# A change to a kernel

A Trainium2 kernel in Tile for eight cores. Each change is traced through the code before it is run; then its result is given, and at the end why.

## The inputs

From the reference program:

~~~python
D_MODEL = 1024
BATCH = 1
SEQ = 256
DEPTH = 2
D_FF = 2816
CHUNK = 128
A_GROUPS = 8
A_GROUP_DIM = 128
A_WIDTH = A_GROUPS * A_GROUP_DIM
B_HEAD_DIM = 64
B_WIDTH = D_MODEL
B_HEADS = B_WIDTH // B_HEAD_DIM
DECAY_LORA = 64
AAA_LORA = 64
MV_LORA = 32
GATE_WIDTH = 2 * D_MODEL
SHIFT_WIDTH_FIRST = 3 * B_WIDTH + DECAY_LORA + AAA_LORA
SHIFT_WIDTH_REST = SHIFT_WIDTH_FIRST + MV_LORA
IN_WIDTH_FIRST = GATE_WIDTH + 2 * A_WIDTH + SHIFT_WIDTH_FIRST
IN_WIDTH_REST = GATE_WIDTH + 2 * A_WIDTH + SHIFT_WIDTH_REST
NORM_EPS = 1e-6
LN_EPS = 1e-5
GN_EPS = 64e-5
kernel_name = "hybrid_gmlp_rwkv7_macaron"
_first_inputs = setup_float32
_narrow_inputs = setup_float32
~~~

The reference program's inputs, by name, type and shape, before any split over the cores:

~~~text
x: bfloat16 [1, 256, 1024]
w_in_first: bfloat16 [1024, 7296]
mu_first: bfloat16 [3200]
w_in_rest: bfloat16 [1, 1024, 7328]
mu_rest: bfloat16 [1, 3232]
rwkv_v0: bfloat16 [1, 1024]
rwkv_v2: bfloat16 [1, 32, 1024]
ffn1_norm: bfloat16 [2, 1024]
ffn1_w_gu: bfloat16 [2, 1024, 5632]
ffn1_w_down: bfloat16 [2, 2816, 1024]
mix_norm: bfloat16 [2, 1024]
sgu_ln_g: bfloat16 [2, 1024]
sgu_ln_b: bfloat16 [2, 1024]
sgu_w_s: bfloat16 [2, 8, 128, 128]
sgu_b_s: bfloat16 [2, 8, 128]
rwkv_w0: bfloat16 [2, 1024]
rwkv_w2: bfloat16 [2, 64, 1024]
rwkv_a0: bfloat16 [2, 1024]
rwkv_a2: bfloat16 [2, 64, 1024]
rwkv_k_k: bfloat16 [2, 1024]
rwkv_k_a: bfloat16 [2, 1024]
rwkv_r_k: bfloat16 [2, 16, 64]
rwkv_gn_g: bfloat16 [2, 1024]
rwkv_gn_b: bfloat16 [2, 1024]
w_proj_a: bfloat16 [2, 1024, 1024]
w_proj_b: bfloat16 [2, 1024, 1024]
w_out: bfloat16 [2, 1024, 1024]
ffn2_norm: bfloat16 [2, 1024]
ffn2_w_gu: bfloat16 [2, 1024, 5632]
ffn2_w_down: bfloat16 [2, 2816, 1024]
final_norm: bfloat16 [1024]
~~~

## The kernel

This version passes the check below.

~~~python
import math
from concourse import mybir
import concourse.bass as bass
BF = mybir.dt.bfloat16
F32 = mybir.dt.float32
ACT = mybir.ActivationFunctionType
ALU = mybir.AluOpType
AX = mybir.AxisListType
GROUPS = [list(range(8))]
ALL = ("core_a", "core_b", "hbm")
P = 128
EPS = 1e-6
C0 = math.sqrt(2.0 / math.pi)
CD = -0.5 * math.exp(-0.5)
def input_shard_spec():
    last = (None, ALL)
    return {
        "rwkv_v0": last,
        "rwkv_v2": (None, None, ALL),
        "ffn1_w_down": (None, ALL, None),
        "ffn2_w_down": (None, ALL, None),
        "sgu_ln_g": last,
        "sgu_ln_b": last,
        "sgu_w_s": (None, ALL, None, None),
        "sgu_b_s": (None, ALL, None),
        "rwkv_w0": last,
        "rwkv_w2": (None, None, ALL),
        "rwkv_a0": last,
        "rwkv_a2": (None, None, ALL),
        "rwkv_k_k": last,
        "rwkv_k_a": last,
        "rwkv_r_k": (None, ALL, None),
        "rwkv_gn_g": last,
        "rwkv_gn_b": last,
        "w_proj_a": (None, None, ALL),
        "w_proj_b": (None, None, ALL),
        "w_out": (None, ALL, None),
    }
V_W0, V_A0, V_V0, V_KK, V_KA = 0, 2, 4, 6, 8
V_GNG, V_GNB, V_LNG, V_LNB, V_RK = 10, 12, 14, 16, 18
V_MU = (20, 24)
V_MV = 28
NV = 29
V_NM, V_N2, V_N1 = 0, 2, 4
OFFS = {"r": 4096, "k": 5120, "v": 6144, "va": 3072, "u": 2048, "ga": 0, "gb": 1024}
def kernel(tc, ins, outs):
    from contextlib import ExitStack
    with ExitStack() as es:
        _body(es, tc, ins, outs)
def _body(es, tc, ins, outs):
    nc = tc.nc
    out = outs[0]
    pid = nc.sync.partition_id()
    pool = lambda name, bufs=1, **k: es.enter_context(tc.tile_pool(name=name, bufs=bufs, **k))
    cst = pool("cst")
    wts = pool("wts")
    rcv = pool("rcv")
    wkp = [pool("wka"), pool("wkb")]
    psp = [pool("psa", 4, space=bass.MemoryType.PSUM), pool("psb", 4, space=bass.MemoryType.PSUM)]
    def bank(h, shape, dt=F32):
        return psp[h].tile(shape, dt, name="bank")
    def sb(h, shape, dt, name, bufs=1):
        return wkp[h].tile(shape, dt, name=name, bufs=bufs)
    mm = nc.tensor.matmul
    act = nc.scalar.activation
    V = nc.vector
    sync = nc.sync
    adma = nc.scalar.dma_start
    sdma = sync.dma_start
    g = nc.gpsimd
    identf = cst.tile([P, P], F32, name="identf")
    V.memset(identf[:], 1.0)
    sel = lambda o, i, op, base, pat, cm, fill=0.0: g.affine_select(
        out=o, in_=i, compare_op=op, fill=fill, base=base, pattern=pat, channel_multiplier=cm)
    sel(identf[:], identf[:], ALU.is_equal, 0, [[-1, P]], 1)
    ident = cst.tile([P, P], BF, name="ident")
    V.tensor_copy(ident[:], identf[:])
    rowg = cst.tile([8, P], BF, name="rowg")
    adma(out=rowg[:], in_=ins["ffn1_norm"][0].rearrange("(k p) -> k p", k=8))
    xin = [cst.tile([P, 1024], BF, name=f"xin{h}") for h in range(2)]
    sdma(out=xin[0][:], in_=ins["x"][0, 0:P, :])
    adma(out=xin[1][:], in_=ins["x"][0, P:2 * P, :])
    W = {}
    ffw = []
    for i in range(3):
        t = {}
        for key in "gu":
            t[key] = wts.tile([P, 8, 384], BF, name=f"ff{key}{i}")
            V.memset(t[key][:, :, 352:384], 0.0)
        t["d"] = wts.tile([P, 3, 1024], BF, name=f"ffd{i}")
        ffw.append(t)
    chain = []
    def wdma(out, in_, throttle):
        i = sdma(out=out, in_=in_)
        if throttle and len(chain) >= 2:
            tc.add_manual_dep(i.ins, chain[-2].ins.name,
                              mybir.DependencyInfo(mybir.DependencyClass.Sync, mybir.DependencyReason.DATA))
        chain.append(i)
    def load_ffn(l, f, thr, slot):
        gu, dn = ins[f"{f}_w_gu"], ins[f"{f}_w_down"]
        t = ffw[slot]
        for key, base in (("g", 0), ("u", 2816)):
            src = gu[l, :, bass.ds(pid * 352 + base, 352)].rearrange("(k p) m -> p k m", p=P)
            n = 2 if thr else 4
            for q in range(0, 8, n):
                wdma(t[key][:, q:q + n, 0:352], src[:, q:q + n, :], thr)
        if thr:
            for q in range(2):
                wdma(t["d"][:, q, :], dn[l, q * P:(q + 1) * P, :], thr)
        else:
            wdma(t["d"][:, 0:2, :], dn[l, 0:2 * P, :].rearrange("(q p) m -> p q m", p=P), thr)
        wdma(t["d"][0:96, 2, :], dn[l, 256:352, :], thr)
        W[f, l] = t
    def load_in(l, thr, keys):
        src = ins["w_in_first"][:, :] if l == 0 else ins["w_in_rest"][0, :, :]
        nl = 128 if l == 0 else 160
        if ("in", l) not in W:
            pos = {"r": 0, "k": 128, "v": 256, "l": 384, "ga": 384 + nl, "gb": 512 + nl, "u": 640 + nl, "va": 768 + nl}
            W["in", l] = (wts.tile([P, 8, 896 + nl], BF, name="win"), pos)
        w, pos = W["in", l]
        for key in keys:
            if key == "l":
                wdma(w[:, :, 384:384 + nl], src[:, 7168:7168 + nl].rearrange("(k p) m -> p k m", p=P), thr)
            else:
                wdma(w[:, :, pos[key]:pos[key] + 128],
                     src[:, bass.ds(pid * 128 + OFFS[key], 128)].rearrange("(k p) m -> p k m", p=P), thr)
    def load_po(l, thr):
        pa = wts.tile([P, 2, 8, P], BF, name="wp")
        wdma(pa[:, 0], ins["w_proj_a"][l].rearrange("(k p) m -> p k m", p=P), thr)
        wdma(pa[:, 1], ins["w_proj_b"][l].rearrange("(k p) m -> p k m", p=P), thr)
        wo = wts.tile([P, 1024], BF, name="wo")
        wdma(wo[:], ins["w_out"][l], thr)
        W["p", l] = pa
        W["o", l] = wo
    load_ffn(0, "ffn1", False, 0)
    xsl = cst.tile([P, 2, P], BF, name="xsl")
    sdma(out=xsl[:], in_=ins["x"][0, :, bass.ds(pid * P, P)].rearrange("(h p) f -> p h f", p=P))
    rows = cst.tile([NV, P], BF, name="rows")
    V.memset(rows[:], 0.0)
    rowsn = cst.tile([6, P], BF, name="rowsn")
    for nm, r in (("mix_norm", V_NM), ("ffn2_norm", V_N2), ("ffn1_norm", V_N1)):
        sdma(out=rowsn[r:r + 2, :], in_=ins[nm][:, bass.ds(pid * P, P)])
    gfb = cst.tile([P, P], BF, name="gfb")
    load_in(0, True, ("l", "k", "r", "v"))
    for l in range(2):
        mu = ins["mu_first"][0:3200] if l == 0 else ins["mu_rest"][0, 0:3200]
        sdma(out=rows[V_MU[l]:V_MU[l] + 3, :],
             in_=mu[0:3072].rearrange("(j f) -> j f", j=3)[:, bass.ds(pid * P, P)])
    load_in(0, True, ("va", "u", "ga", "gb"))
    load_po(0, True)
    sdma(out=gfb[:], in_=ins["final_norm"][bass.ds(pid * P, P)].partition_broadcast(P))
    load_ffn(0, "ffn2", True, 1)
    load_ffn(1, "ffn1", True, 2)
    load_in(1, True, ("l", "k", "r", "v", "va", "u", "ga", "gb"))
    load_po(1, True)
    ones = cst.tile([P, P], BF, name="ones")
    V.memset(ones[:], 1.0)
    onesf = cst.tile([P, P], F32, name="onesf")
    V.memset(onesf[:], 1.0)
    m1 = cst.tile([P, 2, P], BF, name="m1")
    m2 = cst.tile([P, 3, P], BF, name="m2")
    V.memset(m1[:], -1.0)
    V.memset(m2[:], 1.0)
    V.memset(m2[:, 1, :], -1.0)
    sel(m1[:, 0, :], m1[:, 0, :], ALU.is_gt, 0, [[1, P]], -1)
    sel(m1[:, 1, :], m1[:, 1, :], ALU.is_gt, 0, [[-1, P]], 1)
    sel(m2[:, 0, :], m2[:, 0, :], ALU.is_gt, 0, [[1, P]], -1)
    sel(m2[:, 1, :], m2[:, 1, :], ALU.is_ge, 0, [[1, P]], -1)
    sel(m2[:, 2, :], m2[:, 2, :], ALU.is_ge, 0, [[1, P]], -1)
    low = cst.tile([P, P], BF, name="low")
    V.memset(low[:], 1.0)
    sel(low[:], low[:], ALU.is_ge, 0, [[-1, P]], 1)
    bd1 = cst.tile([P, P], BF, name="bd1")
    V.memset(bd1[:], 0.0)
    V.memset(bd1[0:64, 0:64], 1.0)
    V.memset(bd1[64:128, 64:128], 1.0)
    hsel = cst.tile([P, 2], BF, name="hsel")
    V.memset(hsel[:], 0.0)
    V.memset(hsel[0:64, 0:1], 1.0)
    V.memset(hsel[64:128, 1:2], 1.0)
    mhalf = cst.tile([P, 2], F32, name="mhalf")
    V.memset(mhalf[:], -0.5)
    ceps = cst.tile([P, 1], F32, name="ceps")
    V.memset(ceps[:], EPS / 8)
    def rsqrt(o, i, n=1):
        g.tensor_tensor(o, i, mhalf[:, 0:n], ALU.pow)
    wsl = cst.tile([P, 2, P], BF, name="wsl")
    bsbc = cst.tile([P, 2, P], BF, name="bsbc")
    w2p = [cst.tile([P, P], BF, name=f"w2p{l}") for l in range(2)]
    a2p = [cst.tile([P, P], BF, name=f"a2p{l}") for l in range(2)]
    v2 = cst.tile([32, P], BF, name="v2")
    for t in w2p + a2p:
        V.memset(t[:], 0.0)
    gdma = g.dma_start
    def load_small():
        for nm, r in (("rwkv_w0", V_W0), ("rwkv_a0", V_A0), ("rwkv_k_k", V_KK), ("rwkv_k_a", V_KA),
                      ("rwkv_gn_g", V_GNG), ("rwkv_gn_b", V_GNB)):
            gdma(out=rows[r:r + 2, :], in_=ins[nm][:, :])
        for nm, r in (("sgu_ln_g", V_LNG), ("sgu_ln_b", V_LNB)):
            gdma(out=rows[r:r + 2, :], in_=ins[nm][:, :])
        gdma(out=rows[V_RK:V_RK + 2, :], in_=ins["rwkv_r_k"].rearrange("l h d -> l (h d)"))
        gdma(out=rows[V_V0:V_V0 + 1, :], in_=ins["rwkv_v0"][:, :])
        for l in range(2):
            mu = ins["mu_first"][0:3200] if l == 0 else ins["mu_rest"][0, 0:3200]
            gdma(out=rows[V_MU[l] + 3:V_MU[l] + 4, :], in_=mu[3072:3200].rearrange("(o f) -> o f", o=1))
        gdma(out=rows[V_MV:V_MV + 1, 0:32], in_=ins["mu_rest"][0:1, 3200:3232])
        for l in range(2):
            gdma(out=w2p[l][0:64, :], in_=ins["rwkv_w2"][l])
            gdma(out=a2p[l][64:128, :], in_=ins["rwkv_a2"][l])
        gdma(out=wsl[:], in_=ins["sgu_w_s"].rearrange("l g t s -> t (l g) s"))
        gdma(out=bsbc[:], in_=ins["sgu_b_s"].rearrange("l g t -> (l g t)").partition_broadcast(P).rearrange("p (l t) -> p l t", l=2))
        gdma(out=v2[:], in_=ins["rwkv_v2"][0])
    col = lambda t, i: t[:, i:i + 1]
    T = {}
    def prep_norms():
        pt = bank(1, [P, 6], BF)
        nc.tensor.transpose(pt[:], rowsn[:], ident[:6, :6])
        nv = cst.tile([P, 6], F32, name="nv")
        V.tensor_copy(nv[:], pt[:])
        nh = cst.tile([P, 6], F32, name="nh")
        V.tensor_scalar(nh[:], nv[:], 0.5, None, ALU.mult)
        nq = cst.tile([P, 6], F32, name="nq")
        V.tensor_scalar(nq[:], nv[:], 0.25, None, ALU.mult)
        T.update(nv=nv, nh=nh, nq=nq)
    def prep_vectors():
        pt = bank(0, [P, NV], BF)
        nc.tensor.transpose(pt[:], rows[:], ident[:NV, :NV])
        vec = cst.tile([P, NV], F32, name="vec")
        V.tensor_copy(vec[:], pt[:])
        om = cst.tile([P, NV], F32, name="om")
        V.tensor_scalar(om[:], vec[:], -1.0, 1.0, ALU.mult, ALU.add)
        hv = cst.tile([P, NV], F32, name="hv")
        V.tensor_scalar(hv[:], vec[:], 0.5, None, ALU.mult)
        oka = cst.tile([P, 2], F32, name="oka")
        V.tensor_scalar(oka[:], hv[:, V_KA:V_KA + 2], -1.0, 1.0, ALU.mult, ALU.add)
        T.update(vec=vec, om=om, hv=hv, oka=oka)
    def prep_spatial():
        for l in range(2):
            V.tensor_mul(wsl[:, l, :], wsl[:, l, :], low[:])
            pw = bank(l, [P, P], BF)
            nc.tensor.transpose(pw[:], wsl[:, l, :], ident[:])
            t = cst.tile([P, P], BF, name=f"wsT{l}")
            V.tensor_copy(t[:], pw[:])
            pw2 = bank(l, [P, P])
            mm(pw2[:], lhsT=ones[:], rhs=t[:], start=True, stop=True)
            b = cst.tile([P, P], F32, name=f"sgb{l}")
            V.tensor_scalar(b[:], bsbc[:, l, :], 0.5, None, ALU.mult)
            V.scalar_tensor_tensor(b[:], pw2[:], col(T["hv"], V_LNB + l), b[:], ALU.mult, ALU.add)
            T["wsT", l] = t
            T["sgb", l] = b
    R = {}
    for h in range(2):
        for nm in ("x0", "x1", "x2", "p0", "p1", "p2", "ya", "yb"):
            R[nm, h] = rcv.tile([P, 8, P], BF, name=f"r{nm}{h}")
        for nm in ("t0", "t1", "t2"):
            R[nm, h] = rcv.tile([P, 8, 1], F32, name=f"r{nm}{h}")
        R["s", h] = rcv.tile([P, 8, 2], F32, name=f"rs{h}")
    NSEM = 2 * 24
    cc = es.enter_context(tc.collective(replica_groups=GROUPS, shared_outs=[t[:] for t in R.values()], sems=NSEM))
    free_sems = list(cc.sems)
    def send(dst, src, pat):
        s = free_sems.pop()
        cc.remote_dma_broadcast_einops(dst[:], src[:], remote_sem=s, **pat)
        cc.wait_inc(s, 16, acquire=[dst[:]])
    AG = dict(repeat="R p f -> S p R f")
    A2A = dict(rearrange="R p S f -> S p R f")
    vfirst = [cst.tile([P, P], BF, name=f"vfirst{h}") for h in range(2)]
    lsx = [cst.tile([P, P + 1], F32, name=f"lsx{h}") for h in range(2)]
    Q = [cst.tile([P, 5, P + 1], F32, name=f"q{h}") for h in range(2)]
    for h in range(2):
        V.memset(lsx[h][:, 0:1], 0.0)
    V.memset(Q[0][:, :, 0:1], 0.0)
    st = [dict(), dict()]
    def bcast(h, rs):
        pr = bank(h, [P, P])
        mm(pr[:], lhsT=rs[:].to_broadcast([P, P]), rhs=identf[:], start=True, stop=True)
        rsb = sb(h, [P, P], F32, "rsb")
        nc.scalar.copy(rsb[:], pr[:])
        return rsb
    def init(h):
        d = st[h]
        pT = bank(h, [P, 8, P], BF)
        for k in range(8):
            nc.tensor.transpose(pT[:, k, :], xin[h][:, k * P:(k + 1) * P], ident[:])
        hT = sb(h, [P, 8, P], BF, "part", 2)
        for q in (0, 4):
            V.tensor_mul(hT[:, q:q + 4], pT[:, q:q + 4], T["g8"][:, q:q + 4].unsqueeze(2).to_broadcast([P, 4, P]))
        sq0 = sb(h, [P, 8, P], BF, "part", 2)
        ss = sb(h, [P, 1], F32, "ss")
        act(sq0[:].rearrange("p k f -> p (k f)"), xin[h][:], ACT.Square, scale=1.0 / 32, accum_out=ss[:])
        V.tensor_scalar(ss[:], ss[:], EPS, None, ALU.add)
        rsqrt(ss[:], ss[:])
        d["rsc"] = ss
        d["xr"] = hT
    def init_x(h):
        d = st[h]
        px = bank(h, [P, P], BF)
        nc.tensor.transpose(px[:], xsl[:, h, :], ident[:])
        x = sb(h, [P, P], F32, "x", 2)
        V.tensor_copy(x[:], px[:])
        xg = sb(h, [P, P], F32, "xg")
        V.tensor_scalar(xg[:], x[:], col(T["nv"], V_NM), None, ALU.mult)
        d.update(x=x, xg=xg)
    def recv(h, n):
        d = st[h]
        ss = sb(h, [P, 1], F32, "ss")
        V.tensor_reduce(ss[:], R[f"t{n}", h][:].rearrange("p r o -> p (r o)"), AX.X, ALU.add)
        rs = sb(h, [P, 1], F32, "rs")
        rsqrt(rs[:], ss[:])
        d["rsc"] = rs
        d["xr"] = R[f"x{n}", h]
    def partials(h, make, dst):
        part = sb(h, [P, 8, P], BF, "part", 2)
        for a, b, eng in ((0, 4, nc.scalar.copy), (4, 6, V.tensor_copy), (6, 8, nc.scalar.copy)):
            pd = bank(h, [P, b - a, P])
            for m in range(a, b):
                make(pd[:, m - a, :], m)
            eng(part[:, a:b, :], pd[:])
            if a == 0:
                yield
        send(dst, part, A2A)
        yield
    def gather(h, n, scale, gi, gnext):
        d = st[h]
        rp = R[f"p{n}", h]
        pm = bank(h, [P, P])
        for r in range(8):
            mm(pm[:], lhsT=ident[:], rhs=rp[:, r, :], start=(r == 0), stop=(r == 7))
        gs = T["nq"] if scale == 0.25 else T["nh"]
        pl = sb(h, [P, P], BF, "pl")
        V.scalar_tensor_tensor(pl[:], pm[:], col(gs, gi), d["xg"][:], ALU.mult, ALU.add)
        send(R[f"x{n}", h], pl, AG)
        yield
        xn = sb(h, [P, P], F32, "x", 2)
        V.scalar_tensor_tensor(xn[:], pm[:], scale, d["x"][:], ALU.mult, ALU.add)
        sq = sb(h, [P, P], BF, "xsq")
        act(sq[:], xn[:], ACT.Square, scale=1.0 / 32)
        pss = bank(h, [P, 1])
        mm(pss[:], lhsT=sq[:], rhs=ones[:, 0:1], start=True, stop=True)
        tl = sb(h, [P, 1], F32, "tl1")
        act(tl[:], pss[:], ACT.Identity, bias=ceps[:])
        send(R[f"t{n}", h], tl, AG)
        d["x"] = xn
        if gnext is not None:
            xg = sb(h, [P, P], F32, "xg")
            V.tensor_scalar(xg[:], xn[:], col(T["nv"], gnext), None, ALU.mult)
            d["xg"] = xg
        else:
            px = bank(h, [P, P])
            nc.tensor.transpose(px[:], xn[:], identf[:])
            xt = sb(h, [P, P], F32, "xg")
            nc.scalar.copy(xt[:], px[:])
            d["xt"] = xt
        yield
    def ffn(h, l, f, n):
        d = st[h]
        w = W[f, l]
        xr = d["xr"]
        def proj(o, key, m):
            for k in range(8):
                mm(o, lhsT=w[key][:, k, m * P:(m + 1) * P], rhs=xr[:, k, :], start=(k == 0), stop=(k == 7))
        pg = [bank(h, [P, 2, P]), bank(h, [P, 1, P])]
        for m in range(3):
            proj(pg[m // 2][:, m % 2, :], "g", m)
            if m == 1:
                rsb = bcast(h, d["rsc"])
        yield
        parts = ((0, 2), (2, 3))
        rbn = lambda n: rsb[:].unsqueeze(1).to_broadcast([P, n, P])
        gz = sb(h, [P, 3, P], F32, "gz")
        th = sb(h, [P, 3, P], BF, "th")
        for i, (b, e) in enumerate(parts):
            V.tensor_mul(gz[:, b:e, :], pg[i][:], rbn(e - b))
            act(th[:, b:e, :], gz[:, b:e, :], ACT.Tanh, scale=0.5)
        g2 = sb(h, [P, 3, P], F32, "g2")
        V.tensor_mul(g2[:], gz[:], rbn(3))
        pu = [bank(h, [P, 2, P]), bank(h, [P, 1, P])]
        for m in range(3):
            proj(pu[m // 2][:, m % 2, :], "u", m)
        s1 = sb(h, [P, 3, P], F32, "s1")
        a = sb(h, [P, 3, P], BF, "act")
        for b, e in parts:
            V.scalar_tensor_tensor(s1[:, b:e, :], th[:, b:e, :], 1.0, g2[:, b:e, :], ALU.add, ALU.mult)
        for i, (b, e) in enumerate(parts):
            V.tensor_mul(a[:, b:e, :], s1[:, b:e, :], pu[i][:])
        yield
        def make(o, m):
            for k in range(3):
                kp = P if k < 2 else 96
                mm(o, lhsT=w["d"][:kp, k, m * P:(m + 1) * P], rhs=a[:kp, k, :], start=(k == 0), stop=(k == 2))
        yield from partials(h, make, R[f"p{n}", h])
    def mix1(h, l):
        d = st[h]
        vec, om, hv, oka = T["vec"], T["om"], T["hv"], T["oka"]
        w, pos = W["in", l]
        mu0 = V_MU[l]
        xr, q = d["xr"], Q[h]
        rbn = lambda n: rsb[:].unsqueeze(1).to_broadcast([P, n, P])
        def proj(o, key, n=P, off=0):
            for k in range(8):
                c = pos[key] + off
                mm(o, lhsT=w[:, k, c:c + n], rhs=xr[:, k, :], start=(k == 0), stop=(k == 7))
        pa = bank(h, [P, 2, P])
        proj(pa[:, 0, :], "l")
        proj(pa[:, 1, :], "k")
        rsb = bcast(h, d["rsc"])
        V.tensor_mul(q[:, 0:2, 1:P + 1], pa[:], rbn(2))
        yield
        pb = bank(h, [P, 2, P])
        proj(pb[:, 0, :], "r")
        proj(pb[:, 1, :], "v")
        def shift(j, i, name, n=P):
            t = sb(h, [P, P], F32, "sh", 2)
            act(t[:n], q[:n, j, 1:P + 1], ACT.Copy, scale=om[:n, i:i + 1])
            o = sb(h, [P, P], BF, name)
            V.scalar_tensor_tensor(o[:n], q[:n, j, 0:P], vec[:n, i:i + 1], t[:n], ALU.mult, ALU.add)
            return o
        lo = shift(0, mu0 + 3, "lo")
        act(lo[0:64, :], lo[0:64, :], ACT.Tanh)
        kx = shift(1, mu0 + 1, "kx")
        k2 = sb(h, [P, P], BF, "k2")
        act(k2[:], kx[:], ACT.Square, scale=col(vec, V_KK + l))
        yield
        pz = bank(h, [P, 2, P])
        mm(pz[:, 0, :], lhsT=w2p[l][:], rhs=lo[:], start=True, stop=True)
        mm(pz[:, 1, :], lhsT=a2p[l][:], rhs=lo[:], start=True, stop=True)
        tw = sb(h, [P, P], F32, "tw")
        act(tw[:], pz[:, 0, :], ACT.Tanh, scale=0.5, bias=col(hv, V_W0 + l))
        ta = sb(h, [P, P], F32, "ta")
        act(ta[:], pz[:, 1, :], ACT.Tanh, scale=0.5, bias=col(hv, V_A0 + l))
        ls = lsx[h]
        V.tensor_tensor_scan(ls[:, 1:P + 1], tw[:], onesf[:], 0.0, ALU.add, ALU.add)
        nm = sb(h, [P, 2], F32, "nm")
        V.tensor_scalar(nm[:, 1:2], ls[:, 64:65], CD, None, ALU.mult)
        V.tensor_scalar(nm[:, 0:1], ls[:, 64:65], -CD, None, ALU.mult)
        e2 = sb(h, [P, P], F32, "e2")
        act(e2[:], ls[:, 1:P + 1], ACT.Exp, scale=-CD, bias=nm[:, 1:2])
        e1 = sb(h, [P, P + 1], F32, "e1")
        act(e1[:], ls[:], ACT.Exp, scale=CD, bias=nm[:, 0:1])
        pn = bank(h, [P, 2])
        mm(pn[:], lhsT=k2[:], rhs=hsel[:], start=True, stop=True)
        rn = sb(h, [P, 2], F32, "rn")
        V.tensor_scalar(rn[:], pn[:], 1e-24, None, ALU.max)
        rb = sb(h, [P, 2], BF, "rb")
        with nc.allow_low_precision("bf16 keys"):
            V.reciprocal(rb[:], rn[:])
        pva = bank(h, [P, P])
        for k in range(8):
            mm(pva[:], lhsT=xr[:, k, :], rhs=w[:, k, pos["va"]:pos["va"] + P], start=(k == 0), stop=(k == 7))
        yield
        prn = bank(h, [P, P])
        for i in range(2):
            mm(prn[64 * i:64 * i + 64, :], lhsT=rb[:, i:i + 1].to_broadcast([P, 64]), rhs=ident[:], start=True, stop=True)
        b1 = sb(h, [P, P], F32, "b1")
        V.scalar_tensor_tensor(b1[:], ta[:], 1.0, e2[:], ALU.add, ALU.mult)
        V.scalar_tensor_tensor(b1[:], kx[:], hv[:, V_KK + l:V_KK + l + 1], b1[:], ALU.mult, ALU.mult)
        al = sb(h, [P, P], BF, "al")
        V.scalar_tensor_tensor(al[:], kx[:], col(vec, V_KK + l), e1[:, 0:P], ALU.mult, ALU.mult)
        bke = sb(h, [P, 2, P], BF, "bke")
        V.tensor_mul(bke[:, 0, :], prn[:], b1[:])
        fa = sb(h, [P, P], F32, "fa")
        act(fa[:], ta[:], ACT.Identity, scale=hv[:, V_KA + l:V_KA + l + 1], bias=oka[:, l:l + 1])
        pu = bank(h, [P, P])
        proj(pu[:], "u")
        yield
        hs = (slice(0, 64), slice(64, 128))
        nat, kat = [], []
        for i in range(2):
            s = hs[i]
            pgm = bank(h, [P, 2, P])
            mm(pgm[:, 0, :], lhsT=bke[s, 0, :], rhs=al[s, :], start=True, stop=True)
            mm(pgm[:, 1, :], lhsT=al[s, :], rhs=bke[s, 0, :], start=True, stop=True)
            t = sb(h, [P, 2, P], BF, f"na{i}")
            V.tensor_mul(t[:], pgm[:], m1[:])
            nat.append(t)
        V.tensor_mul(q[:, 2:4, 1:P + 1], pb[:], rbn(2))
        rx = shift(2, mu0 + 0, "rx")
        vx = shift(3, mu0 + 2, "vx")
        z = sb(h, [P, 2, P], F32, "z")
        stt = sb(h, [P, 2], F32, "stt")
        gg = {}
        def gelu(j):
            zz = z[:, j, :]
            zq = sb(h, [P, P], F32, "zq", 2)
            act(zq[:], zz, ACT.Square, scale=math.sqrt(0.044715))
            V.scalar_tensor_tensor(zq[:], zq[:], 1.0, zz, ALU.add, ALU.mult)
            act(zq[:], zq[:], ACT.Tanh, scale=C0)
            gj = sb(h, [P, P], F32, f"ge{j}")
            kw = dict(accum_out=stt[:, 0:1]) if j == 1 else {}
            V.scalar_tensor_tensor(gj[:], zq[:], 1.0, zz, ALU.add, ALU.mult, **kw)
            gg[j] = gj
        act(z[:, 1, :], pva[:], ACT.Copy, scale=d["rsc"][:])
        gelu(1)
        gq = sb(h, [P, P], BF, "gq")
        act(gq[:], gg[1][:], ACT.Square, accum_out=stt[:, 1:2])
        send(R["s", h], stt, AG)
        if l == 1:
            pc = bank(h, [P, P])
            proj(pc[0:32, :], "l", 32, P)
            V.tensor_mul(q[0:32, 4, 1:P + 1], pc[0:32, :], rsb[0:32, :])
            mx = shift(4, V_MV, "mx", 32)
        yield
        if l == 1:
            pv = bank(h, [P, P])
            mm(pv[:], lhsT=v2[:], rhs=mx[0:32, :], start=True, stop=True)
            tv = sb(h, [P, P], F32, "tv")
            act(tv[:], pv[:], ACT.Tanh, scale=0.5, bias=col(hv, V_V0))
            dv = sb(h, [P, P], F32, "dv")
            V.tensor_sub(dv[:], vfirst[h][:], vx[:])
            V.scalar_tensor_tensor(dv[:], tv[:], 1.0, dv[:], ALU.add, ALU.mult)
            V.scalar_tensor_tensor(vx[:], dv[:], 0.5, vx[:], ALU.mult, ALU.add)
        else:
            nc.scalar.copy(vfirst[h][:], vx[:])
        if h == 0:
            V.tensor_copy(Q[1][:, 0:4, 0:1], q[:, 0:4, P:P + 1])
            if l == 1:
                V.tensor_copy(Q[1][0:32, 4, 0:1], q[0:32, 4, P:P + 1])
        kp = sb(h, [P, P], F32, "kp")
        V.tensor_mul(kp[:], kx[:], fa[:])
        V.tensor_mul(bke[:, 1, :], kp[:], e2[:])
        ro = sb(h, [P, P], BF, "ro")
        V.tensor_mul(ro[:], rx[:], e1[:, 1:P + 1])
        ptr = bank(h, [P, 3, P], BF)
        tok = sb(h, [P, 3, P], BF, "tok")
        nc.tensor.transpose(ptr[:, 0, :], vx[:], ident[:])
        if h == 0:
            nc.tensor.transpose(ptr[:, 1, :], bke[:, 1, :], ident[:])
            nc.tensor.transpose(ptr[:, 2, :], bke[:, 0, :], ident[:])
            nc.scalar.copy(tok[:, 0:2, :], ptr[:, 0:2, :])
            act(tok[:, 2, :], ptr[:, 2, :], ACT.Copy, scale=-1.0)
        else:
            nc.scalar.copy(tok[:, 0, :], ptr[:, 0, :])
        for i in range(2):
            s = hs[i]
            pgm = bank(h, [P, 3, P])
            mm(pgm[:, 0, :], lhsT=bke[s, 1, :], rhs=al[s, :], start=True, stop=True)
            mm(pgm[:, 1, :], lhsT=bke[s, 0, :], rhs=ro[s, :], start=True, stop=True)
            mm(pgm[:, 2, :], lhsT=bke[s, 1, :], rhs=ro[s, :], start=True, stop=True)
            t = sb(h, [P, 3, P], BF, f"ka{i}")
            V.tensor_mul(t[:], pgm[:], m2[:])
            kat.append(t)
        if h == 0:
            dl = sb(h, [P, 1], F32, "dl")
            act(dl[:], ls[:, P:P + 1], ACT.Exp, scale=CD, bias=nm[:, 0:1])
            d["dl"] = dl
        else:
            em = sb(h, [P, 1], F32, "em")
            act(em[:], ls[:, 64:65], ACT.Exp, scale=CD)
            cb = sb(h, [P, 1], F32, "cb")
            V.tensor_mul(cb[:], em[:], st[0]["dl"][:])
            st[0]["cb"] = cb
        d.update(al=al, ro=ro, nat=nat, kat=kat, tok=tok, gv=gg[1])
        yield
        pg = bank(h, [P, 2, P])
        proj(pg[:, 0, :], "ga")
        proj(pg[:, 1, :], "gb")
        bo = sb(h, [P, P], BF, "bo")
        V.scalar_tensor_tensor(bo[:], rx[:], col(vec, V_RK + l), kp[:], ALU.mult, ALU.mult)
        pbn = bank(h, [P, P])
        mm(pbn[:], lhsT=bd1[:], rhs=bo[:], start=True, stop=True)
        V.tensor_mul(z[:, 0, :], pu[:], rsb[:])
        gelu(0)
        bon = sb(h, [P, P], F32, "bon")
        V.tensor_mul(bon[:], pbn[:], vx[:])
        act(bon[:], bon[:], ACT.Identity, bias=col(vec, V_GNB + l))
        tg = sb(h, [P, 2, P], F32, "tg")
        V.tensor_mul(tg[:], pg[:], rbn(2))
        act(tg[:], tg[:], ACT.Tanh, scale=0.5)
        d.update(gu=gg[0], tg=tg, bon=bon)
        yield
    def spatial(h, l):
        d = st[h]
        sr = sb(h, [P, 2], F32, "sr")
        V.tensor_reduce(sr[:], R["s", h][:].rearrange("p r s -> p s r"), AX.X, ALU.add)
        mv = sb(h, [P, 4], F32, "mv")
        V.tensor_scalar(mv[:, 0:2], sr[:], 1.0 / 1024, None, ALU.mult)
        V.tensor_mul(mv[:, 2:3], mv[:, 0:1], mv[:, 0:1])
        V.tensor_sub(mv[:, 3:4], mv[:, 1:2], mv[:, 2:3])
        V.tensor_scalar(mv[:, 3:4], mv[:, 3:4], 0.0, 4e-5, ALU.max, ALU.add)
        rv = sb(h, [P, 1], F32, "rv")
        rsqrt(rv[:], mv[:, 3:4])
        vn = sb(h, [P, P], BF, "vn")
        V.tensor_scalar(vn[:], d["gv"][:], mv[:, 0:1], rv[:], ALU.subtract, ALU.mult)
        psg = bank(h, [P, P])
        mm(psg[:], lhsT=vn[:], rhs=T["wsT", l][:], start=True, stop=True)
        sg = sb(h, [P, P], F32, "sg")
        V.scalar_tensor_tensor(sg[:], psg[:], col(T["hv"], V_LNG + l), T["sgb", l][:], ALU.mult, ALU.add)
        ya = sb(h, [P, P], BF, "ya")
        V.tensor_mul(ya[:], sg[:], d["gu"][:])
        send(R["ya", h], ya, AG)
        yield
    hs = (slice(0, 64), slice(64, 128))
    def neumann(h, l):
        d = st[h]
        nat, kat, tok = d["nat"], d["kat"], d["tok"]
        xt = [nat[i][:, 0, :] for i in range(2)]
        xl = [nat[i][:, 1, :] for i in range(2)]
        if h == 0:
            pr = bank(h, [P, P])
            for i in range(2):
                mm(pr[:, hs[i]], lhsT=kat[i][:, 0, :], rhs=tok[:, 0, hs[i]], start=True, stop=True)
            u = sb(h, [P, P], BF, "u", 2)
            nc.scalar.copy(u[:], pr[:])
            yield
        else:
            mt = sb(h, [P, 2, P], BF, "mt", 2)
            for i in range(2):
                V.tensor_add(mt[:, i, :], nat[i][:, 0, :], ident[:])
        def apply_u():
            nonlocal u
            pm = bank(h, [P, P])
            for i in range(2):
                mm(pm[:, hs[i]], lhsT=xt[i], rhs=u[:, hs[i]], start=True, stop=True)
            un = sb(h, [P, P], BF, "u", 2)
            V.tensor_add(un[:], pm[:], u[:])
            u = un
        for it in range(1, 7):
            last = it == 6
            px = [bank(h, [P, 2, P]) for i in range(2)]
            for i in range(2):
                if not last or h == 1:
                    mm(px[i][:, 0, :], lhsT=xt[i], rhs=xl[i], start=True, stop=True)
                if not last or h == 0:
                    mm(px[i][:, 1, :], lhsT=xl[i], rhs=xt[i], start=True, stop=True)
            if h == 0:
                apply_u()
            xs = []
            for i in range(2):
                x2 = sb(h, [P, 2, P], BF, f"xx{i}", 2)
                cp = nc.scalar.copy
                if not last:
                    cp(x2[:], px[i][:])
                else:
                    cp(x2[:, 1 - h, :], px[i][:, 1 - h, :])
                xs.append(x2)
            xl = [t[:, 0, :] for t in xs]
            xt = [t[:, 1, :] for t in xs]
            if h == 1:
                pm = bank(h, [P, 2, P])
                for i in range(2):
                    mm(pm[:, i, :], lhsT=xl[i], rhs=mt[:, i, :], start=True, stop=True)
                mn = sb(h, [P, 2, P], BF, "mt", 2)
                V.tensor_add(mn[:], pm[:], mt[:])
                mt = mn
            yield
        if h == 0:
            apply_u()
            d["u"] = u
        else:
            d["mt"] = mt
        yield
    def wkv_out(h, l):
        d = st[h]
        kat, tok, ro = d["kat"], d["tok"], d["ro"]
        if h == 0:
            u = d["u"]
            pst = bank(h, [P, P])
            mm(pst[:], lhsT=tok[:, 1, :], rhs=tok[:, 0, :], start=True, stop=False)
            mm(pst[:], lhsT=tok[:, 2, :], rhs=u[:], start=False, stop=True)
            s0 = sb(h, [P, P], BF, "s0")
            V.scalar_tensor_tensor(s0[:], pst[:], d["cb"][:], bd1[:], ALU.mult, ALU.mult)
            d["s0"] = s0
        else:
            s0 = st[0]["s0"]
            pr = bank(h, [P, P])
            mm(pr[:], lhsT=d["al"][:], rhs=s0[:], start=True, stop=False)
            for i in range(2):
                mm(pr[:, hs[i]], lhsT=kat[i][:, 0, :], rhs=tok[:, 0, hs[i]], start=False, stop=(i == 1))
            rr = sb(h, [P, P], BF, "u", 2)
            nc.scalar.copy(rr[:], pr[:])
            pu = bank(h, [P, P])
            for i in range(2):
                mm(pu[:, hs[i]], lhsT=d["mt"][:, i, :], rhs=rr[:, hs[i]], start=True, stop=True)
            u = sb(h, [P, P], BF, "u", 2)
            nc.scalar.copy(u[:], pu[:])
            yield
        py = bank(h, [P, P])
        if h == 1:
            mm(py[:], lhsT=ro[:], rhs=s0[:], start=True, stop=False)
        for i in range(2):
            mm(py[:, hs[i]], lhsT=kat[i][:, 2, :], rhs=tok[:, 0, hs[i]], start=(h == 0), stop=False)
            mm(py[:, hs[i]], lhsT=kat[i][:, 1, :], rhs=u[:, hs[i]], start=False, stop=(h == 0 or i == 1))
        bs = sb(h, [P, 2, 6], F32, "bs")
        ba = sb(h, [P, 2, 2], F32, "ba")
        for i in range(2):
            V.bn_stats(bs[:, i, :], py[:, hs[i]])
        for i in range(2):
            V.bn_aggr(ba[:, i, :], bs[:, i, :])
        yv = sb(h, [P, 2], F32, "yv")
        V.tensor_scalar(yv[:], ba[:, :, 1], 64e-5, None, ALU.add)
        yr = sb(h, [P, 2], F32, "yr")
        rsqrt(yr[:], yv[:], 2)
        yn = sb(h, [P, P], BF, "yn")
        for i in range(2):
            V.tensor_scalar(yn[:, hs[i]], py[:, hs[i]], ba[:, i, 0:1], yr[:, i:i + 1], ALU.subtract, ALU.mult)
        yield
        pt = bank(h, [P, P], BF)
        nc.tensor.transpose(pt[:], yn[:], ident[:])
        yb = sb(h, [P, P], BF, "yb")
        V.scalar_tensor_tensor(yb[:], pt[:], col(T["vec"], V_GNG + l), d["bon"][:], ALU.mult, ALU.add)
        send(R["yb", h], yb, AG)
        yield
    def merge(h, l):
        d = st[h]
        wp, wo, tg = W["p", l], W["o", l], d["tg"]
        pp = []
        for a, nm in ((0, "ya"), (1, "yb")):
            pa = bank(h, [P, P])
            for r in range(8):
                mm(pa[:], lhsT=wp[:, a, r, :], rhs=R[nm, h][:, r, :], start=(r == 0), stop=(r == 7))
            mg = sb(h, [P, P], F32, f"mg{a}")
            V.scalar_tensor_tensor(mg[:], tg[:, a, :], 1.0, pa[:], ALU.add, ALU.mult)
            pp.append(mg)
            yield
        mb = sb(h, [P, P], BF, "mb")
        V.tensor_add(mb[:], pp[0][:], pp[1][:])
        yield from partials(h, lambda o, m: mm(o, lhsT=wo[:, m * P:(m + 1) * P], rhs=mb[:], start=True, stop=True), R["p1", h])
    def last_gather(h):
        d = st[h]
        rp = R["p2", h]
        pm = bank(h, [P, P])
        for r in range(8):
            mm(pm[:], lhsT=rp[:, r, :], rhs=ident[:], start=(r == 0), stop=(r == 7))
        xn = sb(h, [P, P], F32, "x", 2)
        V.scalar_tensor_tensor(xn[:], pm[:], 0.25, d["xt"][:], ALU.mult, ALU.add)
        sq = sb(h, [P, P], BF, "xsq")
        tl = sb(h, [P, 1], F32, "tl1")
        act(sq[:], xn[:], ACT.Square, scale=1.0 / 32, accum_out=tl[:])
        pl = sb(h, [P, P], BF, "pl")
        V.tensor_mul(pl[:], xn[:], gfb[:])
        send(R["t2", h], tl, AG)
        send(R["x2", h], pl, AG)
        yield
    def finish(h):
        ss = sb(h, [P, 1], F32, "ss")
        V.tensor_reduce(ss[:], R["t2", h][:].rearrange("p r o -> p (r o)"), AX.X, ALU.add)
        V.tensor_scalar(ss[:], ss[:], EPS, None, ALU.add)
        rs = sb(h, [P, 1], F32, "rs")
        rsqrt(rs[:], ss[:])
        fo = sb(h, [P, 8, P], BF, "part", 2)
        V.tensor_scalar(fo[:, 0:4, :], R["x2", h][:, 0:4, :], rs[:], None, ALU.mult)
        act(fo[:, 4:8, :], R["x2", h][:, 4:8, :], ACT.Copy, scale=rs[:])
        for q in range(2):
            sdma(out=out[0, h * P:(h + 1) * P, 512 * q:512 * q + 512],
                 in_=fo[:, 4 * q:4 * q + 4, :].rearrange("p r f -> p (r f)"))
    def run(gen, n=99):
        for _ in range(n):
            if next(gen, 0) == 0:
                return
    def both(main, side, order):
        for c in order:
            run(main if c == "m" else side, 1)
        run(main)
        run(side)
    NEXT = {0: (0.25, V_NM, V_N2), 1: (0.5, V_N2, V_N1), 2: (0.25, V_N1, V_NM)}
    def gath(h, l, n):
        sc, gi, gn = NEXT[n]
        gi += l if n < 2 else 1
        gn = None if (l == 1 and n == 1) else (gn + l if n == 0 else gn + 1)
        return gather(h, n, sc, gi, gn)
    es.enter_context(tc.manual_schedule(engines={mybir.EngineType.PE, mybir.EngineType.Pool}))
    A, B = 0, 1
    pg8 = bank(0, [P, 8], BF)
    nc.tensor.transpose(pg8[:], rowg[:], ident[:8, :8])
    g8 = cst.tile([P, 8], F32, name="g8")
    V.tensor_copy(g8[:], pg8[:])
    T["g8"] = g8
    init(A)
    init(B)
    load_small()
    def weave(order, **gens):
        for t in order.split():
            if t[0] == "!":
                gens[t[1:]]()
            elif t[-1] == "*":
                run(gens[t[:-1]])
            else:
                run(gens[t], 1)
    side = iter(())
    for l in range(2):
        if l == 1:
            recv(A, 2)
        weave("f f s f s f*", f=ffn(A, l, "ffn1", 0), s=side)
        run(side)
        if l == 0:
            prep_norms()
            init_x(A)
            init_x(B)
        else:
            recv(B, 2)
        weave("f f s f s f*", f=ffn(B, l, "ffn1", 0), s=(gA := gath(A, l, 0)))
        run(gA)
        recv(A, 0)
        def prep():
            if l == 0:
                load_ffn(1, "ffn2", True, 0)
                prep_spatial()
        if l == 0:
            prep_vectors()
        weave("a gB a gB* a a !prep a !recvB b a b nA nA a* b nA nA b nA sA* nA b nA nA* b oA nB b* nB oA nB sB* nB oA* nB nB* "
              "jA oB jA oB jB jA oB* jA* gA jB jB gA* jB*",
              a=mix1(A, l), b=mix1(B, l), gB=gath(B, l, 0), nA=neumann(A, l), nB=neumann(B, l),
              sA=spatial(A, l), sB=spatial(B, l), oA=wkv_out(A, l), oB=wkv_out(B, l),
              jA=merge(A, l), jB=merge(B, l), gA=gath(A, l, 1), recvB=lambda: recv(B, 0), prep=prep)
        recv(A, 1)
        weave("f f s f s f*", f=ffn(A, l, "ffn2", 2), s=(gB := gath(B, l, 1)))
        run(gB)
        recv(B, 1)
        if l == 0:
            weave("f f s f s f*", f=ffn(B, l, "ffn2", 2), s=(gA := gath(A, l, 2)))
            run(gA)
            side = gath(B, l, 2)
        else:
            weave("f f s f f*", f=ffn(B, l, "ffn2", 2), s=last_gather(A))
            run(last_gather(B))
            finish(A)
            finish(B)
~~~

## The check

Each version is built for the chip and then run in the instruction-level simulator with its race detector on. The run must end, and the outputs must be finite and agree with the reference within bounds. A version can fail by a data race, a semaphore race, a deadlock, NaN or inf, wrong values, a read of memory that it has not written, or a refusal by the build. The simulator fills memory that was never written with NaN and refuses most reads of bytes that still belong to an earlier tile. Tile gives a tile its slot at its first write; tiles of one tag take their slots in the order in which the code first writes them, while other ready work may be reordered; a deadlock over slots is found when the kernel is built.

## Change 1, to the kernel above

~~~diff
--- before.py
+++ after.py
@@ -204,6 +204,7 @@
             mu = ins["mu_first"][0:3200] if l == 0 else ins["mu_rest"][0, 0:3200]
             gdma(out=rows[V_MU[l] + 3:V_MU[l] + 4, :], in_=mu[3072:3200].rearrange("(o f) -> o f", o=1))
         gdma(out=rows[V_MV:V_MV + 1, 0:32], in_=ins["mu_rest"][0:1, 3200:3232])
+    def load_small2():
         for l in range(2):
             gdma(out=w2p[l][0:64, :], in_=ins["rwkv_w2"][l])
             gdma(out=a2p[l][64:128, :], in_=ins["rwkv_a2"][l])
@@ -236,15 +237,15 @@
         T.update(vec=vec, om=om, hv=hv, oka=oka)
     def prep_spatial():
         for l in range(2):
-            V.tensor_mul(wsl[:, l, :], wsl[:, l, :], low[:])
+            g.tensor_tensor(wsl[:, l, :], wsl[:, l, :], low[:], ALU.mult)
+            b = cst.tile([P, P], F32, name=f"sgb{l}")
+            g.tensor_scalar(b[:], bsbc[:, l, :], 0.5, None, ALU.mult)
             pw = bank(l, [P, P], BF)
             nc.tensor.transpose(pw[:], wsl[:, l, :], ident[:])
             t = cst.tile([P, P], BF, name=f"wsT{l}")
             V.tensor_copy(t[:], pw[:])
             pw2 = bank(l, [P, P])
             mm(pw2[:], lhsT=ones[:], rhs=t[:], start=True, stop=True)
-            b = cst.tile([P, P], F32, name=f"sgb{l}")
-            V.tensor_scalar(b[:], bsbc[:, l, :], 0.5, None, ALU.mult)
             V.scalar_tensor_tensor(b[:], pw2[:], col(T["hv"], V_LNB + l), b[:], ALU.mult, ALU.add)
             T["wsT", l] = t
             T["sgb", l] = b
@@ -437,6 +438,16 @@
         act(e2[:], ls[:, 1:P + 1], ACT.Exp, scale=-CD, bias=nm[:, 1:2])
         e1 = sb(h, [P, P + 1], F32, "e1")
         act(e1[:], ls[:], ACT.Exp, scale=CD, bias=nm[:, 0:1])
+        if h == 0:
+            dl = sb(h, [P, 1], F32, "dl")
+            act(dl[:], ls[:, P:P + 1], ACT.Exp, scale=CD, bias=nm[:, 0:1])
+            d["dl"] = dl
+        else:
+            em = sb(h, [P, 1], F32, "em")
+            act(em[:], ls[:, 64:65], ACT.Exp, scale=CD)
+            cb = sb(h, [P, 1], F32, "cb")
+            V.tensor_mul(cb[:], em[:], st[0]["dl"][:])
+            st[0]["cb"] = cb
         pn = bank(h, [P, 2])
         mm(pn[:], lhsT=k2[:], rhs=hsel[:], start=True, stop=True)
         rn = sb(h, [P, 2], F32, "rn")
@@ -473,6 +484,7 @@
             t = sb(h, [P, 2, P], BF, f"na{i}")
             V.tensor_mul(t[:], pgm[:], m1[:])
             nat.append(t)
+        d["nat"] = nat
         V.tensor_mul(q[:, 2:4, 1:P + 1], pb[:], rbn(2))
         rx = shift(2, mu0 + 0, "rx")
         vx = shift(3, mu0 + 2, "vx")
@@ -539,17 +551,7 @@
             t = sb(h, [P, 3, P], BF, f"ka{i}")
             V.tensor_mul(t[:], pgm[:], m2[:])
             kat.append(t)
-        if h == 0:
-            dl = sb(h, [P, 1], F32, "dl")
-            act(dl[:], ls[:, P:P + 1], ACT.Exp, scale=CD, bias=nm[:, 0:1])
-            d["dl"] = dl
-        else:
-            em = sb(h, [P, 1], F32, "em")
-            act(em[:], ls[:, 64:65], ACT.Exp, scale=CD)
-            cb = sb(h, [P, 1], F32, "cb")
-            V.tensor_mul(cb[:], em[:], st[0]["dl"][:])
-            st[0]["cb"] = cb
-        d.update(al=al, ro=ro, nat=nat, kat=kat, tok=tok, gv=gg[1])
+        d.update(al=al, ro=ro, kat=kat, tok=tok, gv=gg[1])
         yield
         pg = bank(h, [P, 2, P])
         proj(pg[:, 0, :], "ga")
@@ -592,17 +594,11 @@
     hs = (slice(0, 64), slice(64, 128))
     def neumann(h, l):
         d = st[h]
-        nat, kat, tok = d["nat"], d["kat"], d["tok"]
+        nat = d["nat"]
         xt = [nat[i][:, 0, :] for i in range(2)]
         xl = [nat[i][:, 1, :] for i in range(2)]
-        if h == 0:
-            pr = bank(h, [P, P])
-            for i in range(2):
-                mm(pr[:, hs[i]], lhsT=kat[i][:, 0, :], rhs=tok[:, 0, hs[i]], start=True, stop=True)
-            u = sb(h, [P, P], BF, "u", 2)
-            nc.scalar.copy(u[:], pr[:])
-            yield
-        else:
+        u = None
+        if h == 1:
             mt = sb(h, [P, 2, P], BF, "mt", 2)
             for i in range(2):
                 V.tensor_add(mt[:, i, :], nat[i][:, 0, :], ident[:])
@@ -622,7 +618,7 @@
                     mm(px[i][:, 0, :], lhsT=xt[i], rhs=xl[i], start=True, stop=True)
                 if not last or h == 0:
                     mm(px[i][:, 1, :], lhsT=xl[i], rhs=xt[i], start=True, stop=True)
-            if h == 0:
+            if h == 0 and it > 1:
                 apply_u()
             xs = []
             for i in range(2):
@@ -633,6 +629,15 @@
                 else:
                     cp(x2[:, 1 - h, :], px[i][:, 1 - h, :])
                 xs.append(x2)
+            if h == 0 and it == 1:
+                yield
+                kat, tok = d["kat"], d["tok"]
+                pr = bank(h, [P, P])
+                for i in range(2):
+                    mm(pr[:, hs[i]], lhsT=kat[i][:, 0, :], rhs=tok[:, 0, hs[i]], start=True, stop=True)
+                u = sb(h, [P, P], BF, "u", 2)
+                nc.scalar.copy(u[:], pr[:])
+                apply_u()
             xl = [t[:, 0, :] for t in xs]
             xt = [t[:, 1, :] for t in xs]
             if h == 1:
@@ -783,6 +788,7 @@
         weave("f f s f s f*", f=ffn(A, l, "ffn1", 0), s=side)
         run(side)
         if l == 0:
+            load_small2()
             prep_norms()
             init_x(A)
             init_x(B)
@@ -797,8 +803,8 @@
                 prep_spatial()
         if l == 0:
             prep_vectors()
-        weave("a gB a gB* a a !prep a !recvB b a b nA nA a* b nA nA b nA sA* nA b nA nA* b oA nB b* nB oA nB sB* nB oA* nB nB* "
-              "jA oB jA oB jB jA oB* jA* gA jB jB gA* jB*",
+        weave("a gB a a gB* !recvB a !prep b a nA b a nA b nA b nA a* b nA sA* nA b nA b nA* oA nB b* nB oA nB sB* nB oA* nB nB* "
+              "jA oB jA oB jA jB oB* jA* gA jB gA* jB*",
               a=mix1(A, l), b=mix1(B, l), gB=gath(B, l, 0), nA=neumann(A, l), nB=neumann(B, l),
               sA=spatial(A, l), sB=spatial(B, l), oA=wkv_out(A, l), oB=wkv_out(B, l),
               jA=merge(A, l), jB=merge(B, l), gA=gath(A, l, 1), recvB=lambda: recv(B, 0), prep=prep)
~~~

### Trace

1. Hunks in order.
   - `load_small` is split: the gdma loads of `w2p`, `a2p`, `wsl`, `bsbc`, `v2` move to `load_small2`.
   - `prep_spatial`: the `low` mask multiply and the 0.5 scaling move from `V` to `g`, ahead of the transpose.
   - `mix1`: `dl`, `em`, `cb` move from the sixth segment to the third.
   - `mix1`: `d["nat"]` is set in the fifth segment, and `d.update` drops it.
   - `neumann`: A no longer starts with `pr`/`u`. It does the `it == 1` squaring, yields, then reads `kat`/`tok`, makes `u`, and applies it.
   - The call `load_small2()` goes before `prep_norms()`.
   - The weave string is reordered.

2. `load_small2`. Who writes these bytes before their first read? `w2p`/`a2p` are first read in `mm(pz[:, 0, :], lhsT=w2p[l][:], ...)`, in `mix1` segment 3. `wsl`/`bsbc` are first read in `prep_spatial`, and `v2` at l == 1. The call precedes all of these in program order, and it follows the `V.memset` of `w2p`/`a2p`. The rows that `prep_vectors` transposes stay in `load_small`. Closed.

3. `prep_spatial` on Pool. Are the operands legal? `wsl`, `low`, `bsbc` and `b` are all SBUF `cst` tiles. The Trainium skill's PSUM page bars GpSimd only from PSUM, and `pw2` is still read by `V.scalar_tensor_tensor`. The Pool order is gdma issue, then mask, then scale, and neither waits on later Pool work. The GPSIMD page warns about successive Pool instructions reading partitions of another core; these elementwise operations read and write the same partitions. `T["hv"]` exists, because `prep_vectors()` runs before the weave. Closed.

4. `dl`/`cb`. In A segment 3, `dl` reads `ls[:, P:P + 1]` and `nm[:, 0:1]`, both written just above it. B segment 3 reads `st[0]["dl"]`. In the new string the third `a` stands before the third `b`, so the name is there in both layers. `cb` is read in `wkv_out(A)`, at `oA`, after the third `b`. Each tag has one slot per layer, and the earlier tile's reader comes before the later first write. Closed.

5. Token-by-token run of the new string: a1, gB1, a2, a3, `gB*`, recvB, a4, prep, b1, a5, nA, b2, a6, nA, b3, nA, b4, nA, `a*`, b5, and on.
   - `recv(B, 0)` runs before b1, so `d["xr"]` and `d["rsc"]` are fresh.
   - The first nA needs `d["nat"]`, set in a5.
   - The second nA needs `kat`/`tok`, set in a6. All names are bound in time.

6. `neumann` values. Does the late `apply_u` use the right power? At `it == 1` it runs before `xl`/`xt` are reassigned, so `xt` is still `nat[i][:, 0, :]`, as before. Passes 2 to 6 call it before their reassignment, and the last call follows the loop. The product is unchanged. `nonlocal u` finds `u = None`. Closed.

7. PSUM banks of pool `psa` (four). Held over the yields of `mix1`: `pb` from a2 to a5, `pva` from a3 to a5, `pu` from a4 to a7.
   - After a4 three are held. `prep` with l = 0 takes one, which `V.tensor_copy` frees, then one for `pw2`.
   - In a5 each `pgm` takes the fourth, freed by `V.tensor_mul(t[:], pgm[:], m1[:])`. Then `pb` and `pva` go.
   - First nA: `pu` and two `px`, three. Second nA: `pu`, `pr`, `pm`.
   - it = 2 and it = 3: `pu`, two `px`, `pm`, four, and their copies depend on nothing in a7.
   - a7: `pu`, `pg`, `pbn`. No cycle is found.

8. State shared between A and B: `Q`. Does B's earlier start still follow what A hands over? `shift` reads `q[:n, j, 0:P]`, which starts at column 0. For B that is `Q[1][:, j, 0]`.
   - Writers of `Q[1]` column 0: `V.memset(Q[0][:, :, 0:1], 0.0)` covers `Q[0]` only. The multiplies write columns `1:P + 1`. The only writer is `V.tensor_copy(Q[1][:, 0:4, 0:1], q[:, 0:4, P:P + 1])` under `if h == 0`, in A segment 6.
   - B's readers: segment 2, `lo = shift(0, mu0 + 3, "lo")` and `kx = shift(1, mu0 + 1, "kx")`.
   - Old string: a1, a2, a3, a4, prep, a5, recvB, b1, a6, b2. The handover came before the read.
   - New string: b1, a5, nA, b2, a6. B segment 2 is traced before A segment 6.

9. Could the scheduler still put the copy first? Tile takes its dependencies from the traced access history. The copy traced after the `shift` read becomes a write after a read, so it is held behind the read. At l = 0 the bytes `Q[1][:, 0, 0]` and `Q[1][:, 1, 0]` have had no write at all when `V.scalar_tensor_tensor(o[:n], q[:n, j, 0:P], vec[:n, i:i + 1], t[:n], ALU.mult, ALU.add)` reads them. `Q[1]` sits in `cst`, with one buffer and its own name, so no other tile supplies these bytes.

10. Consequence. The simulator supplies NaN for never-written memory, so `lo` and `kx` of B take NaN in column 0 if the run goes on, and `k2`, `pz` and the scan spread it. At l = 1 the column would hold layer 0's handover, which is finite but stale. The j = 2 and j = 3 shifts are in b5, after a6, and mx (j = 4) is also in b5, so these are in order. Only j = 0 and 1 break.

11. Tail of the string. `jA` third runs before `jB` first, and `oB*` sends `yb` of B before the second `jB`, which reads `R["yb", 1]`. `jA*` sends `p1` before `gA` reads it. `jB*` sends B's `p1` before the later `gath(B, l, 1)`. The send count is unchanged against `NSEM`. Closed.

12. Weighing. Only step 8 leaves a fault, and it is certain on every schedule, because the trace order itself places the read first. The first thing met is the read of never-written `Q[1]` column 0 in layer 0; NaN is its consequence and could be the form in which it is reported. The forecast is a failure by a read of memory that was never written.

Verdict before the run: it reads memory that it has not written, or goes out of bounds (chance of passing: 3 in 100).

### Result

The version read memory that it had not written, or went out of bounds.

~~~text
concourse.bass_interp.WorkerFailure: Worker process crashed during simulation: 1 (exit code 1), 2 (exit code 1), 3 (exit code 1), 4 (exit code 1), 5 (exit code 1), 6 (exit code 1), 7 (exit code 1), 8 (exit code 1)
Worker 1 raised RuntimeError: Attempt to read data for sbuf tensor q1_283 (id: 75) accessed memory that's partially uninitialized
(The other workers' errors are in this exception's `raised`, and on stderr.)
~~~

## Trying a fix

Step 8 of the trace found this fault: the message's q1_283 is `Q[1]`, whose column 0 lacks `j` = 0 and 1 in layer 0. The repair hands those two columns over in A's first segment, where they become final, keeping the new weave order.

~~~diff
--- before.py
+++ after.py
@@ -407,4 +407,6 @@
         rsb = bcast(h, d["rsc"])
         V.tensor_mul(q[:, 0:2, 1:P + 1], pa[:], rbn(2))
+        if h == 0:
+            V.tensor_copy(Q[1][:, 0:2, 0:1], q[:, 0:2, P:P + 1])
         yield
         pb = bank(h, [P, 2, P])
@@ -525,5 +527,5 @@
             nc.scalar.copy(vfirst[h][:], vx[:])
         if h == 0:
-            V.tensor_copy(Q[1][:, 0:4, 0:1], q[:, 0:4, P:P + 1])
+            V.tensor_copy(Q[1][:, 2:4, 0:1], q[:, 2:4, P:P + 1])
             if l == 1:
                 V.tensor_copy(Q[1][0:32, 4, 0:1], q[0:32, 4, P:P + 1])
~~~

The copy of `j` = 0 and 1 is now traced in a1, before b2 in both layers; `j` = 2, 3 and 4 are still copied in a6, before b5. In layer 1 the a1 copy follows layer 0's reads by B, so Tile orders it behind them. No tile, bank or semaphore is added. The remaining risk is a fault that the first crash hid, such as a race from the reordered string; the walk through the banks and names shows none. Chance of passing: 90 in 100.

The patched version passed the check.

The run confirms that, with the two hunks together, no read of unwritten bytes remains and the outputs agree; it tested neither hunk alone, and the patched version was not run on a chip. The patch cures the fault. It gives up no part of the change, at the price of one more small `V.tensor_copy` per layer. The copy could also stand in A's second segment, which is traced before b2 too.

## Why change 1 failed

Tile takes dependencies from the traced order, so a copy traced after a read waits for that read and cannot supply it; the message carries the refusal. Before the change the string gave b1, a6, b2, and that order alone protected the two shifts.

Results on a chip would be wrong too (not run): layer 0 would use bytes that the kernel never wrote as the previous token, and layer 1 would use layer 0's values, as the code shows.

The trace in hindsight. Steps 8 and 9 decided it, and their finding holds. "The only writer" in step 8 is false for j = 4, which `V.tensor_copy(Q[1][0:32, 4, 0:1], q[0:32, 4, P:P + 1])` writes at `l == 1`; b2 does not read that plane, so the finding stands. Step 4 is false in "Each tag has one slot per layer": `dl`, `em` and `cb` have one slot each in all (`bufs=1`), shared by both layers; its conclusion stands, since layer 0's readers come first.

Step 10's NaN path was conditional; the run stopped at the read instead. Recounting step 7 gives at most four banks of `psa`. The patched version keeps `load_small2`, the Pool work, the later `u` and the whole new string, so the check accepts what steps 2, 3, 4, 6, 7 and 11 found in order; that says nothing of a chip.

To carry over. When a change reorders interleaved generators, list each value that one hands to another through a shared tile and check, token by token, that the writing segment is traced before the first reading segment in every layer. A write traced later is ordered behind the read, not before it; in the first layer the read then finds bytes never written, in a later one the earlier layer's value.
